# A change to a kernel

A Trainium2 kernel in Tile. Each change is traced through the code before it is run; then its result is given, and at the end why.

## The inputs

From the reference program:

~~~python
D_MODEL = 2048
BATCH = 1
SEQ = 256
DEPTH = 1
HEAD_DIM = 128
N_ATTN_HEADS = 8
ATTN_WIDTH = N_ATTN_HEADS * HEAD_DIM
MOBA_BLOCK = 256
MOBA_TOPK = 3
Q_CHUNK = 32
ROPE_THETA = 10000.0
SSM_WIDTH = D_MODEL // 2
SSM_GROUP = 16
SSM_GROUPS = SSM_WIDTH // SSM_GROUP
SSM_STATE = 64
FFN_HIDDEN = 5632
CONV_WIDTH = 3
N_BRANCHES = 2
N_MOD = 6
IN_WIDTH = 3 * ATTN_WIDTH + SSM_WIDTH + N_BRANCHES * D_MODEL
EPS = 1e-6
NEG_INF = -1e30
kernel_name = 'moba_s5_gated_hybrid_block'
~~~

The reference program's inputs, by name, type and shape:

~~~text
x: float32 [1, 256, 2048]
c: float32 [1, 2048]
positions: int32 [1, 256]
w_mod: float32 [1, 2048, 12288]
b_mod: float32 [1, 12288]
norm1_g: float32 [1, 2048]
w_in: float32 [1, 2048, 8192]
q_norm_g: float32 [1, 128]
k_norm_g: float32 [1, 128]
ssm_lambda_re: float32 [1, 64, 64]
ssm_lambda_im: float32 [1, 64, 64]
ssm_log_dt: float32 [1, 64]
ssm_b_re: float32 [1, 64, 64, 16]
ssm_b_im: float32 [1, 64, 64, 16]
ssm_c_re: float32 [1, 64, 16, 64]
ssm_c_im: float32 [1, 64, 16, 64]
ssm_d: float32 [1, 1024]
w_glu: float32 [1, 1024, 1024]
b_glu: float32 [1, 1024]
w_attn_br: float32 [1, 1024, 2048]
w_ssm_br: float32 [1, 1024, 2048]
w_out: float32 [1, 2048, 2048]
norm2_g: float32 [1, 2048]
w_up: float32 [1, 2048, 11264]
conv_w: float32 [1, 3, 11264]
conv_b: float32 [1, 11264]
w_down: float32 [1, 5632, 2048]
~~~

## The kernel

This version passes the check below. Parts that the changes do not touch are left out, as marked.

~~~python
import math
from contextlib import ExitStack
import numpy as np
import concourse.bass as bass
import concourse.tile as tile
from concourse import mybir
from concourse._compat import with_exitstack
F32 = mybir.dt.float32
F32R = mybir.dt.float32r
BF16 = mybir.dt.bfloat16
I32 = mybir.dt.int32
AF = mybir.ActivationFunctionType
ALU = mybir.AluOpType
AX = mybir.AxisListType
PSUM = bass.MemoryType.PSUM
# ... lines 16 to 18 left out
DH = 128
# ... lines 20 to 23 left out
def _parts(value, bits, n):
    out = []
    for i in range(n - 1):
# ... lines 27 to 29 left out
        out.append(p)
        value -= p
    out.append(float(np.float32(value)))
    return out
@with_exitstack
def block_kernel(ctx: ExitStack, tc: tile.TileContext, I, out):
    nc = tc.nc
    V, A, PE, DMA = nc.vector, nc.scalar, nc.tensor, nc.sync
    const = ctx.enter_context(tc.tile_pool(name="const", bufs=1))
    wp = ctx.enter_context(tc.tile_pool(name="wp", bufs=1))
    act = ctx.enter_context(tc.tile_pool(name="act", bufs=1))
    sm = ctx.enter_context(tc.tile_pool(name="sm", bufs=2))
    ps = ctx.enter_context(tc.tile_pool(name="ps", bufs=1, space=PSUM))
    def mm_tile(shape, name):
        return ps.tile(shape, F32, name=name, tag="mm", bufs=2)
    def bu_tile(shape, name):
        return ps.tile(shape, F32, name=name, tag="bu", bufs=1)
    def py_tile(shape, name):
        return ps.tile(shape, F32, name=name, tag="py", bufs=1)
    def m1_tile(shape, name):
        return ps.tile(shape, F32, name=name, tag="m1", bufs=1)
    def e8(name, dt=F32, shape=(128, 8, 256)):
        return act.tile(list(shape), dt, name=name, tag="e8", bufs=5)
    def pair(kind, c, name, dt=F32R):
        return act.tile([128, 2, 256], dt, name=name, tag=f"{kind}{c}", bufs=1)
    def pairs(kind, c0, n, name):
        tiles = [pair(kind, c, name) for c in range(c0, c0 + n)]
        return lambda k: tiles[k // 2][:, k % 2]
    def head(name, dt=F32):
        return act.tile([128, 256], dt, name=name, tag="head", bufs=16)
    def w4(name, shape, dt=F32):
        if int(np.prod(shape[1:])) > 512:
            return post.tile(list(shape), dt, name=name, tag="w8", bufs=2)
        return sm.tile(list(shape), dt, name=name, tag="w4", bufs=2)
    def wsrc(w, kb, c0):
        return w[kb, c0 // 512]
    CHUNKS = (2, 2, 4, 4, 4)
    EARLY = (2, 1, 1, 1, 1)
    RAW, MRAW, WB, RB = 5, 4, 3, 2
# ... lines 69 to 75 stand in the diff
    place = {"load": 0}
    ring = {"w": lambda: wp.tile([128, 2, 512], F32, name="raw", tag="raw", bufs=RAW)}
    room = {"w": RAW, "mod": MRAW}
    held = {"w": 0, "mod": 0}
    def ring_of(i):
        return "mod" if plan[i][0] == "m" and "mod" in ring else "w"
    def load_next():
        kind, src, _ = plan[place["load"]]
        r = ring_of(place["load"])
        held[r] += 1
        raw = ring[r]()
        if r == "mod" and "lo" in place:
            V.tensor_copy(raw[:, 0, 0:1], place["lo"][:, 0, 0:1].bitcast(F32))
        flat = raw.rearrange("p a b -> p (a b)")
        DMA.dma_start(flat, src)
        loaded.append((raw, r))
# ... lines 92 to 103 left out
    def load_ahead():
        while place["load"] < len(plan):
# ... lines 106 to 109 left out
    def load_until(i):
        while place["load"] <= i and place["load"] < len(plan):
            load_next()
    bg = []
    agenda = {}
    clock = {"step": 0}
    def later(n, fn):
        agenda.setdefault(clock["step"] + n, []).append(fn)
    def spread(g, rate, first=False):
        bg.insert(0 if first else len(bg), [g, rate, 0.0])
    def run_bg():
        for entry in list(bg):
            entry[2] += entry[1]
            while entry[2] >= 1.0:
                entry[2] -= 1.0
                if next(entry[0], None) is None:
                    bg.remove(entry)
                    break
    def take_back(g):
        bg[:] = [entry for entry in bg if entry[0] is not g]
    def drain(g):
        for _ in g:
# ... lines 132 to 134 left out
    def split_hi(i):
        hi = wp.tile([128, 2, 512], F32R, name="whi", tag="whi", bufs=WB)
        A.copy(hi, loaded[i][0])
        hi_lo[i] = [hi, None]
    def split_lo(i):
        lo = wp.tile([128, 2, 512], F32R, name="wlo", tag="wlo", bufs=WB)
# ... lines 141 to 146 left out
    def add_weights(src, fn):
        weights.append(len(plan))
        plan.append(("w", src, fn))
    def add_mod(src, fn):
        plan.append(("m", src, fn))
    def split_ahead(n):
        while done["hi"] <= n + WB - 1 and done["hi"] < len(weights):
# ... lines 154 to 157 left out
    def go(end=None):
        while done["plan"] < (len(plan) if end is None else end):
            i = done["plan"]
            kind, _, fn = plan[i]
# ... lines 162 to 176 left out
    def flush():
        while agenda:
# ... lines 179 to 181 left out
    def chan_block(name, w, c0, kbs, act_hi, act_lo, post, k0=0, w0=None, seed=None, groups=None):
        st = {}
        def step(u, hi, lo):
            if u == 0:
                if groups:
                    st["m"] = []
                    for make, ms in zip((mm_tile, bu_tile, py_tile), groups):
                        part = make([128, len(ms), 256], name)
                        st["m"] += [part[:, i] for i in range(len(ms))]
                else:
                    st["p"] = mm_tile([128, 4, 256], name)
                    st["m"] = [st["p"][:, m] for m in range(4)]
                if seed is not None:
                    src = seed()
                    if isinstance(src, list):
                        for m in range(4):
                            A.copy(st["m"][m], src[m])
# ... lines 199 to 202 left out
            for m in range(4):
                ms = slice(128 * m, 128 * m + 128)
                for k in range(2):
# ... lines 206 to 209 left out
                    PE.matmul(p[m], hi[:, k, ms], act_lo(kk), start=False, stop=False,
                              skip_group_check=True)
# ... lines 212 to 221 left out
    def tok_block(name, w, c0, kbs, act_hi, act_lo, post, k0=0, seed=None):
        st = {}
        def step(u, hi, lo):
# ... lines 225 to 229 left out
            for k in range(2):
                kk = k0 + 2 * u + k
                for t in range(2):
                    ts = slice(128 * t, 128 * t + 128)
                    follow(PE.matmul(p[:, t], act_hi(kk)[:, ts], hi[:, k],
                                     start=u == 0 and k == 0 and seed is None, stop=False,
                                     skip_group_check=True))
                    PE.matmul(p[:, t], act_hi(kk)[:, ts], lo[:, k], start=False, stop=False,
                              skip_group_check=True)
# ... lines 239 to 244 left out
    G = nc.gpsimd
    p0 = const.tile([128, 272], F32, name="p0")
    p1 = const.tile([128, 496], F32, name="p1")
# ... lines 248 to 252 left out
    def take(*shape, dt=F32):
        size = int(np.prod(shape))
        a = scr[:, used[0]:used[0] + size]
        used[0] += size
        assert used[0] <= 2048
        a = a if dt == F32 else a.bitcast(dt)
        if len(shape) == 2:
            a = a.rearrange("p (a b) -> p a b", b=shape[1])
        return a
# ... lines 262 to 265 left out
    cpad = const.tile([128, 16, 32], F32, name="cpad")
# ... lines 267 to 270 left out
    norm1_g, norm2_g, b_mod, ident = p0[:, 16:32], p0[:, 32:48], p0[:, 48:144], p0[:, 144:272]
    ssm_d, b_glu, conv_b = p1[:, 0:8], p1[:, 8:16], p1[:, 16:104]
# ... lines 273 to 278 left out
        for _ in range(3):
# ... lines 280 to 301 left out
        V.tensor_scalar(k, k, RND, None, op0=ALU.subtract)
# ... lines 303 to 310 left out
        V.tensor_scalar(y, y, 1.0, None, op0=ALU.add)
        V.tensor_scalar(k, k, 126.0, 0.0, op0=ALU.add, op1=ALU.max)
        V.tensor_scalar(ki, k, 8388608.0, None, op0=ALU.mult)
        V.tensor_mul(y, y, ki.bitcast(F32))
        V.tensor_scalar(y, y, 2.0, None, op0=ALU.mult)
    def mod_block(part, k0, nk, finish, ps_tile, lag=0):
        st = {}
        n = 128 * nk
        per = 1024 // n
        def step(kb, raw):
            if kb == 0:
                st["p"] = ps_tile([128, n], "modp")
            raw = raw.rearrange("p a b -> p (a b)").rearrange("p (k n) -> p k n", n=n)
            for i in range(per):
                k = per * kb + i
                r0 = 32 * (k % 4)
                mm = PE.matmul(st["p"][r0:r0 + 32], cpad[:, k], raw[:, i], start=k < 4, stop=k >= 12,
                               tile_position=(0, r0))
# ... lines 329 to 331 left out
            if kb == 16 // per - 1:
                rows = sm.tile([128, n], F32, name="rows", tag="rows", bufs=RB)
                A.copy(rows, st["p"])
                if lag:
                    later(lag, lambda: finish(rows))
                else:
                    finish(rows)
        at = 32 * (0, 1, 3, 4).index(part) + 8 * (k0 // 4) + 2 * (k0 % 4)
        parts = [(I["w_m"][at + kb], lambda raw, kb=kb: step(kb, raw)) for kb in range(16 // per)]
        size = max(1, 4 // per)
        return [parts[i:i + size] for i in range(0, len(parts), size)]
    def cols_of(rows, part, k0, nk, dst):
        p = m1_tile([128, nk, 128], "modt")
        for m in range(nk):
            PE.transpose(p[:, m], rows[:, 128 * m:128 * m + 128], ident)
        V.tensor_reduce(dst[:, k0:k0 + nk], p[:, :, 0:128:32], axis=AX.X, op=ALU.add)
        V.tensor_add(dst[:, k0:k0 + nk], dst[:, k0:k0 + nk], b_mod[:, 16 * part + k0:16 * part + k0 + nk])
    def gate_block(part, k0, nk, cb, dst):
        st = {}
        base = 16 * (part // 5)
        def step(k, half, raw):
            flat = raw.rearrange("p a b -> p (a b)")
            if k == 0 and half == 0:
                st["s"] = sm.tile([128, nk, 2], F32, name="gsum", tag="gsum")
                V.tensor_copy(st["s"].rearrange("p a b -> p (a b)"), rb[:, 0:2 * nk])
            sums = st["s"]
            V.scalar_tensor_tensor(flat, flat, 1.0, cb[:, 1024 * half:1024 * half + 1024], op0=ALU.mult,
                                   op1=ALU.mult, accum_out=sums[:, k, half:half + 1])
            if k == nk - 1 and half == 1:
                ks = slice(k0, k0 + nk)
                V.tensor_add(dst[:, ks], sums[:, :, 0], sums[:, :, 1])
                V.tensor_add(dst[:, ks], dst[:, ks], b_mod[:, 16 * part + k0:16 * part + k0 + nk])
        return [[(I["w_g"][base + k0 + k, half], lambda raw, k=k, half=half: step(k, half, raw))]
                for k in range(nk) for half in range(2)]
    def silu_rows(pool):
        cb = pool.tile([128, 2048], F32, name="cb")
        G.dma_start(cb, I["c"].to_broadcast([128, 2048]))
        A.activation(cb, cb, AF.Silu)
# ... lines 370 to 376 left out
    def scale_cols(dst, g, k0, nk):
        s = slice(k0, k0 + nk)
        V.scalar_tensor_tensor(dst[:, s], dst[:, s], 1.0, g[:, s], op0=ALU.add, op1=ALU.mult)
    rb = const.tile([128, 256], F32, name="rb")
    def squares(st, ks, src, lag=0):
        if ks[0] == 0:
            st["p"] = py_tile([128, 256], "sqs")
        sq = w4("sq", (128, len(ks), 256))
        A.activation(sq, src, AF.Square)
        def add():
            for i, k in enumerate(ks):
                r0 = 32 * (k % 4)
                PE.matmul(st["p"][r0:r0 + 32], ones[:, 0:32], sq[:, i], start=k < 4, stop=k >= 12,
                          tile_position=(0, r0))
        if lag:
            later(lag, add)
        else:
            add()
    def norm_rows(st, after=None):
        v2 = sm.tile([128, 2], F32, name="v2", tag="v2", bufs=1)
        r2 = sm.tile([128, 2], F32, name="r2", tag="r2", bufs=1)
        t2 = sm.tile([128, 2], F32, name="t2", tag="t2", bufs=1)
        sqs = w4("sqs", (128, 256))
        V.tensor_copy(sqs, st["p"])
        pv = py_tile([128, 2], "pv")
        for t in range(2):
            PE.matmul(pv[:, t:t + 1], sqs[:, 128 * t:128 * t + 128], ones[:, 0:1], start=True, stop=True)
        V.tensor_scalar(v2, pv, 1.0 / (32 * D), EPS, op0=ALU.mult, op1=ALU.add)
        rsqrt(r2, v2, t2)
        pr = py_tile([128, 256], "pr")
        dg = w4("dg", (128, 2, 128))
        if after is not None:
            V.tensor_copy(dg[:, 0, 0:1], after)
        for t in range(2):
            V.tensor_scalar(dg[:, t], ident, r2[:, t:t + 1], None, op0=ALU.mult)
            PE.matmul(pr[:, 128 * t:128 * t + 128], ones, dg[:, t], start=True, stop=True)
        V.tensor_copy(rb, pr)
    def modulate(c, src, a, sh):
        t = w4("t", (128, 2, 256))
        for i in range(2):
            k = 2 * c + i
            V.scalar_tensor_tensor(t[:, i], src[:, i], a[:, k:k + 1], rb, op0=ALU.mult, op1=ALU.mult)
        HI[c], LO[c] = pair("hi", c, "hi"), pair("lo", c, "lo")
        for i in range(2):
            k = 2 * c + i
            A.activation(HI[c][:, i], t[:, i], AF.Identity, bias=sh[:, k:k + 1])
            V.scalar_tensor_tensor(LO[c][:, i], t[:, i], sh[:, k:k + 1], HI[c][:, i].bitcast(F32),
                                   op0=ALU.add, op1=ALU.subtract)
    def make_h(k0, nk):
        for c in range(k0 // 2, (k0 + nk) // 2):
            modulate(c, xT[c], a1, sh1)
    def mod1(k0, nk):
        def sc(rows):
            cols_of(rows, 1, k0, nk, a1)
            scale_cols(a1, norm1_g, k0, nk)
            place["a1"] = k0
        def sh(rows):
            cols_of(rows, 0, k0, nk, sh1)
            make_h(k0, nk)
        return mod_block(1, k0, nk, sc, m1_tile) + mod_block(0, k0, nk, sh, bu_tile)
    ssm_ctx = ExitStack()
# ... lines 438 to 444 stand in the diff
        pos_i = take(2, dt=I32)
        G.dma_start(pos_i, I["positions"])
        V.tensor_copy(p2[:, 0:1], rb[:, 0:1])
        G.dma_start(p2, I["p2"])
# ... lines 449 to 465 stand in the diff
        while place["a1"] == 0:
            yield 1
        hold(pos[:, 0:1])
        V.tensor_copy(pos, pos_i)
        for h in range(2):
            V.tensor_scalar(ang[:, h], inv, pos[:, h:h + 1], None, op0=ALU.mult)
        yield 1
        yield from reduce_2pi(ang, kk)
        yield 1
        hold(cre[:, 0:1])
        V.tensor_copy(cre, ld)
        yield from exp_exact(den, cre, k, t, ki)
        V.tensor_mul(x, lr, den)
        V.tensor_mul(cos, li, den)
        yield 1
        yield from exp_exact(mag, x, k, t, ki)
        yield 1
        yield from reduce_2pi(cos, k)
        V.tensor_copy(x, cos)
        yield 1
        sincos(cs[0], cs[1], ang, kk)
        sincos(sin, cos, x, k)
# ... lines 488 to 492 left out
        V.tensor_mul(x, mag, cos)
        V.tensor_scalar(x, x, 1.0, None, op0=ALU.subtract)
        V.tensor_mul(k, mag, sin)
        yield 1
        V.tensor_mul(cre, x, lr)
        V.tensor_mul(t, k, li)
        V.tensor_add(cre, cre, t)
        V.tensor_mul(cre, cre, den)
        V.tensor_mul(cim, k, lr)
        V.tensor_mul(t, x, li)
        V.tensor_sub(cim, cim, t)
        V.tensor_mul(cim, cim, den)
        yield 1
        for i in range(2):
            ta = const.tile([128, 2, 128], F32, name=f"ta{i}")
            tb = const.tile([128, 2, 128], F32, name=f"tb{i}")
            ga = gq[:, i:i + 1, 0:64].to_broadcast([128, 2, 64])
            gb = gq[:, i:i + 1, 64:128].to_broadcast([128, 2, 64])
            V.tensor_mul(ta[:, :, 0:64], cs[1], ga)
            V.tensor_mul(ta[:, :, 64:128], cs[1], gb)
            V.scalar_tensor_tensor(tb[:, :, 0:64], cs[0], -1.0, gb, op0=ALU.mult, op1=ALU.mult)
            V.tensor_mul(tb[:, :, 64:128], cs[0], ga)
# ... lines 515 to 532 stand in the diff
                V.tensor_mul(t0, c[:, :, 0:n], bc)
                V.tensor_mul(t1, s[:, :, 0:n], bs)
                V.tensor_sub(c[:, :, n:2 * n], t0, t1)
                yield 1
                V.tensor_mul(t0, c[:, :, 0:n], bs)
                V.tensor_mul(t1, s[:, :, 0:n], bc)
                V.tensor_add(s[:, :, n:2 * n], t0, t1)
# ... lines 540 to 681 stand in the diff
        s16 = sm.tile([128, 2, 8], F32, name="s16", tag="s16", bufs=1)
        r16 = rq if i == 0 else sm.tile([128, 2, 8], F32, name="r16", tag="r16", bufs=1)
        t16 = sm.tile([128, 2, 8], F32, name="t16", tag="t16", bufs=1)
        r4 = raw.rearrange("p t (h d) -> p t h d", d=128)
        junk = w4("junk", (128, 128))
        for t in range(2):
            for h in range(8):
                A.activation(junk, r4[:, t, h], AF.Square, accum_out=s16[:, t, h:h + 1])
        yield 1
        V.tensor_scalar(s16, s16, 1.0 / DH, EPS, op0=ALU.mult, op1=ALU.add)
        rsqrt(r16, s16, t16)
        if i == 0:
            V.tensor_scalar(rq, rq, DH ** -0.5, None, op0=ALU.mult)
        yield 1
        lo, hi = slice(0, 64), slice(64, 128)
        for b in range(2):
            bt = lambda a, s: a[:, :, None, s].to_broadcast([128, 2, 2, s.stop - s.start])
            for hs in (slice(4 * b, 4 * b + 2), slice(4 * b + 2, 4 * b + 4)):
                qb = w4("qb", (128, 2, 2, 128))
                V.tensor_mul(qb[:, :, :, lo], r4[:, :, hs, hi], bt(tb, lo))
                V.tensor_mul(qb[:, :, :, hi], r4[:, :, hs, lo], bt(tb, hi))
                V.tensor_mul(r4[:, :, hs], r4[:, :, hs], bt(ta, slice(0, 128)))
                V.tensor_add(r4[:, :, hs], r4[:, :, hs], qb)
                yield 1
            if i == 1:
                for t in range(2):
                    for h in range(4 * b, 4 * b + 4):
                        A.activation(r4[:, t, h], r4[:, t, h], AF.Copy, scale=r16[:, t, h:h + 1])
            yield 1
            for c in range(2):
                pt = m1_tile([128, 2, 256], "qt")
                for h in range(2):
                    for t in range(2):
                        PE.transpose(pt[:, h, 128 * t:128 * t + 128], r4[:, t, 4 * b + 2 * c + h], ident)
                for h in range(2):
                    dst.append(head("qkT"))
                    A.copy(dst[-1], pt[:, h])
                yield 1
    def attention(qT, kT, v, ya):
        cut = (slice(0, 128), slice(128, 384))
        for h in range(H):
            sc = m1_tile([128, 384], "sc")
            PE.matmul(sc[:, 0:128], qT[h][:, 0:128], kT[h][:, 0:128], start=True, stop=False)
            PE.matmul(sc[:, 0:128], ident_b, mask_b, start=False, stop=True)
            PE.matmul(sc[:, 128:384], qT[h][:, 128:256], kT[h], start=True, stop=False)
            PE.matmul(sc[:, 256:384], ident_b, mask_b, start=False, stop=True)
# ... lines 728 to 733 left out
            V.scalar_tensor_tensor(mx, mx, -1.0, rq[:, :, h], op0=ALU.mult, op1=ALU.mult)
            for t in range(2):
                A.activation(e[:, cut[t]], sc[:, cut[t]], AF.Exp, bias=mx[:, t:t + 1],
# ... lines 737 to 739 left out
            for t in range(2):
                A.activation(e[:, cut[t]], e[:, cut[t]], AF.Copy, scale=l[:, t:t + 1])
# ... lines 742 to 744 left out
            for i in range(3):
                PE.transpose(pt[:, 128 * i:128 * i + 128], e[:, 128 * i:128 * i + 128], ident)
            et = w4("et", (128, 384))
            A.copy(et, pt)
# ... lines 749 to 751 left out
            hs = slice(128 * h, 128 * h + 128)
            PE.matmul(po, v[:, 0, hs], et[:, 0:256], start=True, stop=False)
            PE.matmul(po[:, 128:256], v[:, 1, hs], et[:, 256:384], start=False, stop=True)
            ya[0].append(head("yhi", F32R))
            ya[1].append(head("ylo", F32R))
            A.copy(ya[0][h], po)
# ... lines 758 to 761 left out
    def with_mods(add, n):
        before, wb = len(plan), len(weights)
        add()
# ... lines 765 to 767 left out
        for item in items:
            weights.append(len(plan))
            plan.append(item)
            place["mod"] = place.get("mod", 0.0) + n
            while mods and place["mod"] >= len(mods[0]):
# ... lines 773 to 779 left out
    def all_mods():
        while mods:
# ... lines 782 to 785 left out
    for nk in CHUNKS:
        chunks.append((k0, nk))
# ... lines 788 to 800 left out
    spread(set_gen, R_SET)
    w_in = I["w_in"]
    accs = {}
    sums = {}
# ... lines 805 to 808 left out
    def gather(key, b, c, p, seeded):
        if c == 0 and b == 0:
            accs[key] = e8(key, shape=(128, 2048))
        if key == "u":
            p = p.rearrange("p a b -> p (a b)")
        if c == 0 or seeded:
            A.copy(part(key, b), p)
# ... lines 816 to 819 left out
    gens = {}
    def finished(key):
        if key == "u":
            uT = accs["u"].rearrange("p (c n) -> p c n", c=8)
            gens["uT"] = uT
            gens["scan"] = ssm_scan(uT)
            spread(gens["scan"], R_SCAN)
        if key == "k":
            gens["kT"] = []
            gens["kf"] = qk_finish(accs["k"].rearrange("p (t n) -> p t n", t=2), 1, gens["kT"])
            spread(gens["kf"], R_QK, True)
        if key == "q":
            drain(gens["kf"])
            gens["qT"] = []
            gens["qf"] = qk_finish(accs["q"].rearrange("p (t n) -> p t n", t=2), 0, gens["qT"])
            spread(gens["qf"], R_QK, True)
        if key == "v":
            def attn():
                yield from gens["qf"]
                gens["ya"] = [[], []]
                yield from attention(gens["qT"], gens["kT"], accs["v"].rearrange("p (t n) -> p t n", t=2),
                                     gens["ya"])
            take_back(gens["qf"])
            gens["attn"] = attn()
            spread(gens["attn"], R_ATT, True)
    def mod2(j):
        lag = int(j < 3)
        def sc(rows):
            cols_of(rows, 4, 4 * j, 4, a2)
            scale_cols(a2, norm2_g, 4 * j, 4)
        return (mod_block(4, 4 * j, 4, sc, m1_tile, lag)
                + mod_block(3, 4 * j, 4, lambda rows: cols_of(rows, 3, 4 * j, 4, sh2),
                            m1_tile if j < 3 else bu_tile, lag))
    sig_s = [None, None]
    def sig_post(b, p):
        if b % 2 == 0:
            sig_s[b // 2] = e8("sig_s")
        A.activation(sig_s[b // 2][:, 4 * (b % 2):4 * (b % 2) + 4], p, AF.Sigmoid)
    def keep(b, p):
        if b not in sums:
            sums[b] = [head("gsum") for m in range(4)]
        for m in range(4):
            A.copy(sums[b][m], p[:, m])
    cols = {"u": 3072, "k": 1024, "q": 0, "v": 2048}
    last = len(chunks) - 1
    for c, (k0, nk) in enumerate(chunks):
# ... lines 866 to 873 left out
        for key in "ukgqv" if c == last else "ukqvg":
            for b in range(2 if key != "g" else EARLY[c]):
                def add():
# ... lines 877 to 886 left out
                with_mods(add, rate)
# ... lines 888 to 894 left out
    del mods[len(mods) - LATE:]
    w_a, w_s, w_glu = I["w_attn_br"], I["w_ssm_br"], I["w_glu"]
    def ga_post(b, p):
        if b % 2 == 0:
            mA[b // 2] = e8("mA")
        A.activation(mA[b // 2][:, 4 * (b % 2):4 * (b % 2) + 4], p, AF.Sigmoid)
    def pa_post(b, p):
        ms = slice(4 * (b % 2), 4 * (b % 2) + 4)
        V.tensor_mul(mA[b // 2][:, ms], mA[b // 2][:, ms], p)
    split = {}
    def two_parts(names, k, src):
        A.copy(split[names[0]](k), src)
        V.tensor_sub(split[names[1]](k), src, split[names[0]](k).bitcast(F32))
    uT = gens["uT"]
    for b in range(EARLY[last], 4):
        d = sum(nk for nk, n in zip(CHUNKS, EARLY) if b < n)
# ... lines 911 to 919 stand in the diff
        go()
    drain(gens["attn"])
    ya = gens["ya"]
    for b in range(4):
        with_mods(lambda: chan_block("pap", w_a, 512 * b, 4, lambda k: ya[0][k], lambda k: ya[1][k],
                                     lambda p, b=b: pa_post(b, p)), R_PAP)
        go()
    flush()
    drain(gens["scan"])
    split["yh"], split["yl"] = pairs("hi", 0, 4, "yh"), pairs("hi", 4, 4, "yl")
    for ct in range(8):
        two_parts(("yh", "yl"), ct, uT[:, ct])
    ssm_ctx.close()
    post = ctx.enter_context(tc.tile_pool(name="post", bufs=1))
    ring["mod"] = lambda: post.tile([128, 2, 512], F32, name="mraw", tag="mraw", bufs=MRAW)
    split["sh"], split["sl"] = pairs("lo", 0, 4, "ysh"), pairs("lo", 4, 4, "ysl")
    cb = silu_rows(post)
    def glu_post(b, p):
        sg4 = w4("sg", (128, 4, 256))
        for m in range(4):
            ct = 4 * b + m
            sg = sg4[:, m]
            A.activation(sg, p[:, m], AF.Sigmoid, bias=b_glu[:, ct:ct + 1])
            V.tensor_mul(sg, sg, uT[:, ct])
            two_parts(("sh", "sl"), ct, sg)
    rest, mods[:] = list(mods), []
    parts = [m for j in range(4) for m in gate_block(2, 4 * j, 4, cb, g1)]
    while parts or rest:
# ... lines 948 to 950 left out
    def pp_post(b, p):
# ... lines 952 to 955 left out
        ms = slice(4 * (b % 2), 4 * (b % 2) + 4)
# ... lines 957 to 959 left out
        for m in range(4) if b < 2 else ():
            split.update(mh=merged["h0"], ml=merged["l0"])
            two_parts(("mh", "ml"), 4 * b + m, t[:, m])
        if b >= 2:
            A.copy(merged["h1"][:, ms], t)
# ... lines 965 to 968 left out
    def load_x(i):
        if i % 2 == 0:
            x2.append(e8("x2"))
        s = slice(4 * (i % 2), 4 * (i % 2) + 4)
        G.dma_start(x2[i // 2][:, s].rearrange("p (c a) n -> p c (a n)", a=2),
# ... lines 974 to 981 left out
    for i, n in enumerate(X_AT):
        agenda.setdefault(base + n, []).append(lambda i=i: load_x(i))
    go()
    st2 = {}
    def out_post(b, p, ms=(0, 1, 2, 3)):
        for m in ms:
            k = 4 * b + m
            V.scalar_tensor_tensor(x2[k // 8][:, k % 8], p[m] if len(ms) < 4 else p[:, m], g1[:, k:k + 1],
                                   x2[k // 8][:, k % 8], op0=ALU.mult, op1=ALU.add)
# ... lines 991 to 1007 left out
    def conv(p, dst, m, ct):
        A.activation(dst, p[:, m], AF.Identity, bias=conv_b[:, ct:ct + 1], scale=conv_w[:, 2, ct:ct + 1])
        V.scalar_tensor_tensor(dst[:, 1:256], p[:, m, 0:255], conv_w[:, 1, ct:ct + 1], dst[:, 1:256],
                               op0=ALU.mult, op1=ALU.add)
        V.scalar_tensor_tensor(dst[:, 2:256], p[:, m, 0:254], conv_w[:, 0, ct:ct + 1], dst[:, 2:256],
                               op0=ALU.mult, op1=ALU.add)
    gates, gx = {}, {}
    def gate_post(j, p):
        gates[j] = post.tile([128, 4, 256], F32, name="gate", tag="gate", bufs=2)
        for m in range(4):
            conv(p, gates[j][:, m], m, 44 + 4 * j + m)
            A.activation(gates[j][:, m], gates[j][:, m], AF.Silu)
    def val_post(j, n, p):
        val = post.tile([128, 4, 256], F32, name="val", tag="val", bufs=1)
        if n in (3, 4):
            rows = [[head("gh", F32R), head("gl", F32R)] for m in range(4)]
            gx[j] = lambda i, m: rows[m][i]
# ... lines 1025 to 1027 left out
        for m in range(4):
            conv(p, val[:, m], m, 4 * j + m)
            V.tensor_mul(val[:, m], val[:, m], gates[j][:, m])
            A.copy(gx[j](0, m), val[:, m])
            V.tensor_sub(gx[j](1, m), val[:, m], gx[j](0, m).bitcast(F32))
    osrc = out.rearrange("(k p) n -> p k n", p=128)
    def down_post(hf, b, p, ms=(0, 1, 2, 3)):
        for m in ms:
            k = 4 * b + m
            xk = x2[k // 8][:, k % 8]
            V.scalar_tensor_tensor(xk, p[m] if len(ms) < 4 else p[:, m], g2[:, k:k + 1], xk,
                                   op0=ALU.mult, op1=ALU.add)
# ... lines 1040 to 1053 left out
    for hf, (j0, j1) in enumerate(((0, 6), (6, 11))):
# ... lines 1055 to 1065 left out
def arrange(inputs):
    a = {n: np.asarray(v) for n, v in inputs.items()}
    cols = lambda v: v.reshape(-1, 128).T
    states = lambda v: v.reshape(32, 128).T
    every = lambda v: np.broadcast_to(v.reshape(1, -1), (128, v.size))
    tri = np.where(np.arange(128)[None, :] <= np.arange(128)[:, None], 0.0, NEG)
    half = DH // 2
    inv = 10000.0 ** (-np.arange(half) / half)
    pack = lambda parts: np.ascontiguousarray(np.concatenate([p.astype(np.float32) for p in parts], axis=1))
    tiles = lambda w: w.reshape(w.shape[0] // 256, 2, 128, -1, 512).transpose(0, 3, 2, 1, 4)
    w_mod = a["w_mod"][0].reshape(D, 6, D)
    w_m = []
    for part in (0, 1, 3, 4):
        w = w_mod[:, part]
        t = tiles(w).swapaxes(0, 1).reshape(4, 8, 128, 1024)
        if part < 2:
# ... lines 1082 to 1094 stand in the diff
        "c": a["c"],
        "positions": a["positions"].reshape(2, 128).T,
        "w_m": np.concatenate(w_m),
        "w_g": np.concatenate([w_mod[:, 2].T, w_mod[:, 5].T]).reshape(32, 128, 2, 1024).swapaxes(1, 2),
        "p0": pack([cols(a["c"]), cols(a["norm1_g"]), cols(a["norm2_g"]), cols(a["b_mod"]), np.eye(128)]),
        "p1": pack([cols(a["ssm_d"]), cols(a["b_glu"]), cols(a["conv_b"]),
                    *(cols(a["conv_w"][0, i]) for i in range(3)), tri]),
        "p2": pack([states(a["ssm_lambda_re"]), states(a["ssm_lambda_im"]),
# ... lines 1103 to 1110 stand in the diff
        given[n] = tiles(w).reshape(w.shape[0] // 256, w.shape[1] // 512, 128, 1024)
    return {n: np.ascontiguousarray(v) for n, v in given.items()}
def kernel(**inputs):
    import concourse.bacc as _bacc
    from concourse.bass_utils import run_bass_kernel_spmd as _run
    nc = _bacc.Bacc("TRN2", target_bir_lowering=False, num_devices=1)
    arrays, aps = {}, {}
    for name, a in arrange(inputs).items():
        arrays[f"in_{name}_dram"] = a
        aps[name] = nc.dram_tensor(f"in_{name}_dram", a.shape, mybir.dt.from_np(a.dtype),
                                   kind="ExternalInput").ap()
    out = nc.dram_tensor("out_0_dram", (D, S), F32, kind="ExternalOutput").ap()
    with tile.TileContext(nc) as tc:
        block_kernel(tc, aps, out)
    r = _run(nc, [arrays], core_ids=[0])
    return np.ascontiguousarray(r.results[0]["out_0_dram"].T).reshape(1, S, D)
~~~

## The check

Each version is built for the chip and then run in the instruction-level simulator with its race detector on. The run must end, and the outputs must be finite and agree with the reference within bounds. A version can fail by a data race, a semaphore race, a deadlock, NaN or inf, wrong values, a read of memory that it has not written, or a refusal by the build. The simulator fills memory that was never written with NaN and refuses most reads of bytes that still belong to an earlier tile. Tile gives a tile its slot at its first write; tiles of one tag take their slots in the order in which the code first writes them, while other ready work may be reordered; a deadlock over slots is found when the kernel is built.

## Change 1, to the kernel above

~~~diff
--- before.py
+++ after.py
@@ -69,7 +69,7 @@
     FIRST = 2
     LATE = 4
     X_AT = (12, 17, 26, 30)
-    R_SET, R_SCAN, R_SCAN2, R_QK, R_ATT = 0.9, 0.95, 1.6, 2.0, 2.2
+    R_SET, R_SCAN, R_QK, R_ATT = 0.9, 1.05, 2.0, 2.2
     R_LAST, R_GAP, R_PAP, R_GLU, R_PPP, R_OUT, R_FFN = 1.0, 1.3, 1.3, 0.6, 0.4, 0.9, 0.34
     plan = []
     loaded = []
@@ -438,7 +438,7 @@
     sp = ssm_ctx.enter_context(tc.tile_pool(name="ssm", bufs=1))
     Z = {}
     def s4(name, shape=(128, 2, 2, 256)):
-        return sp.tile(list(shape), F32, name=name, tag="s4", bufs=6)
+        return sp.tile(list(shape), F32, name=name, tag="s4", bufs=3)
     def setup():
         def hold(elem):
             V.tensor_copy(elem, a1[:, place["a1"]:place["a1"] + 1])
@@ -449,17 +449,13 @@
         lr, li, ld = p2[:, 0:32], p2[:, 32:64], p2[:, 64:96]
         gq = p2[:, 96:352].rearrange("p (i n) -> p i n", i=2)
         inv = p2[:, 352:416]
-        mag = sp.tile([128, 32], F32, name="z_mag")
-        Z["mag"] = mag
+        mag = take(32)
         x, k, cos, sin, t, cre, cim, den = (take(32) for _ in range(8))
         ki = take(32, dt=I32)
         pos = take(2)
         ang, kk = take(2, 64), take(2, 64)
         cs = [take(2, 64) for i in range(2)]
         bt = s4("bt", (128, 2, 16, 32))
-        b12 = s4("b12", (128, 2, 16, 32))
-        Z["cre"] = sp.tile([128, 8, 128], F32, name="z_c0")
-        Z["cim"] = sp.tile([128, 8, 128], F32, name="z_c1")
         hold(bt[:, 0, 0, 0:1])
         G.dma_start(bt, I["ssm_b"])
         yield 1
@@ -515,18 +511,18 @@
             Z["tab", i] = (ta, tb)
             yield 1
         pw = take(2, 32)
-        tw = [take(32, 8), take(32, 8)]
+        tw = [s4("tw", (128, 32, 32)) for i in range(2)]
         def square():
             t0, t1 = tw[0][:, :, 0], tw[1][:, :, 0]
             V.tensor_mul(t0, pw[:, 0], pw[:, 0])
             V.tensor_mul(t1, pw[:, 1], pw[:, 1])
             V.scalar_tensor_tensor(pw[:, 1], pw[:, 0], 2.0, pw[:, 1], op0=ALU.mult, op1=ALU.mult)
             V.tensor_sub(pw[:, 0], t0, t1)
-        def table(c, s):
+        def table(c, s, size):
             V.memset(c[:, :, 0], 1.0)
             V.memset(s[:, :, 0], 0.0)
             n = 1
-            while n < 16:
+            while n < size:
                 t0, t1 = tw[0][:, :, 0:n], tw[1][:, :, 0:n]
                 bc = pw[:, 0, :, None].to_broadcast([128, 32, n])
                 bs = pw[:, 1, :, None].to_broadcast([128, 32, n])
@@ -540,142 +536,174 @@
                 square()
                 n *= 2
                 yield 1
-        for n in ("rc", "rs", "ns", "gc", "gs"):
-            Z[n] = sp.tile([128, 32, 16], F32, name="z_" + n)
-        Z["m16"] = sp.tile([128, 32], F32, name="z_m16")
+        lam = sp.tile([128, 2, 2, 32], F32, name="z_lam")
+        m2 = sp.tile([128, 32], F32, name="z_m2")
+        over = sp.tile([128, 2, 32], F32, name="z_over")
+        rot = sp.tile([128, 2, 32, 64], F32, name="z_rot")
+        Z.update(lam=lam, m2=m2, over=over, rot=rot)
         hold(pw[:, 0, 0:1])
         V.tensor_copy(pw[:, 0], cos)
         V.tensor_copy(pw[:, 1], sin)
-        yield from table(Z["rc"], Z["rs"])
-        hold(Z["gc"][:, 0, 1:2])
-        yield from table(Z["gc"], Z["gs"])
-        V.tensor_scalar(Z["ns"], Z["rs"], -1.0, None, op0=ALU.mult)
-        m16 = Z["m16"]
-        V.tensor_mul(m16, mag, mag)
-        for _ in range(3):
-            V.tensor_mul(m16, m16, m16)
-        yield 1
-        for dst, n in ((p1, "p1"), (Z["cre"], "c_re"), (Z["cim"], "c_im")):
+        hold(lam[:, 0, 0, 0:1])
+        V.tensor_mul(lam[:, 0, 0], mag, cos)
+        V.tensor_mul(lam[:, 1, 0], mag, sin)
+        V.tensor_mul(m2, mag, mag)
+        square()
+        for i in range(2):
+            V.tensor_mul(lam[:, i, 1], m2, pw[:, i])
+        yield 1
+        yield from table(rot[:, 0], rot[:, 1], 64)
+        for i in range(2):
+            V.tensor_mul(over[:, i], m2, pw[:, i])
+        yield 1
+        cc = sp.tile([128, 2, 32, 16], F32, name="z_c")
+        for dst, n in ((p1, "p1"), (cc[:, 0], "c_re"), (cc[:, 1], "c_im")):
             hold(dst[:, 0, 0:1] if n != "p1" else dst[:, 0:1])
             G.dma_start(dst, I[n])
         A.copy(ident_b, ident)
         A.copy(mask_b, mask)
+        A.mul(cc[:, 1], cc[:, 1], -1.0)
         crb = cre[:, None, :].to_broadcast([128, 16, 32])
         cib = cim[:, None, :].to_broadcast([128, 16, 32])
-        Z["b"] = []
-        bx2 = [s4("bx", (128, 32, 2, 16)) for i in range(2)]
-        for bx in bx2:
-            G.memset(bx, 0.0)
-        hold(b12[:, 0, 0, 0:1])
+        bb = sp.tile([128, 2, 16, 32], F32, name="z_b")
+        b2 = s4("b2", (128, 16, 32))
+        Z.update(b=bb, c=cc)
+        hold(bb[:, 0, 0, 0:1])
         for i in range(2):
-            b1, b2 = b12[:, 0], b12[:, 1]
-            V.tensor_mul(b1, bt[:, i], crb)
+            V.tensor_mul(bb[:, i], bt[:, i], crb)
             V.tensor_mul(b2, bt[:, 1 - i], cib)
             if i == 0:
-                V.tensor_sub(b1, b1, b2)
+                V.tensor_sub(bb[:, i], bb[:, i], b2)
             else:
-                V.tensor_add(b1, b1, b2)
-            bx = bx2[i]
-            for g in range(2):
-                gs = slice(64 * g, 64 * g + 64)
-                V.tensor_scalar(bx[gs, :, g], b1[gs].rearrange("p h t -> p t h"), 1.0 - 2.0 * i, None,
-                                op0=ALU.mult)
-            yield 1
-        for i in range(2):
-            dst = sp.tile([128, 8, 128], F32, name=f"z_b{i}")
-            for q in range(2):
-                p = py_tile([128, 4, 128], "bxp")
-                for m in range(4):
-                    t = 4 * (4 * q + m)
-                    PE.transpose(p[:, m], bx2[i][:, t:t + 4].rearrange("p a b c -> p (a b c)"), ident)
-                A.copy(dst[:, 4 * q:4 * q + 4], p)
-                yield 1
-            Z["b"].append(dst)
+                V.tensor_add(bb[:, i], bb[:, i], b2)
+            yield 1
     def ssm_scan(u):
+        rot, lam, bb, cc = Z["rot"], Z["lam"], Z["b"], Z["c"]
+        bpad = sp.tile([128, 2, 2, 4, 2, 16], F32, name="bpad")
+        cpad = [sp.tile([128, 2, 3, 4, 2, 16], F32, name=f"cpad{i}") for i in range(2)]
+        blocks = [sp.tile([128, 2, 128], F32, name=f"blocks{i}") for i in range(2)]
+        dec = sp.tile([128, 2, 4, 64], F32, name="dec")
+        for z in (bpad, *cpad, *blocks, dec):
+            G.memset(z, 0.0)
+        bflat = bpad.rearrange("p s i t g h -> p s i (t g h)")
+        halves = [slice(64 * g, 64 * g + 64) for g in range(2)]
         st = {}
-        kept = {}
-        def enter(n):
-            ct, b = divmod(n, 2)
-            st["bu"] = bu_tile([128, 2, 2, 256], "bu")
-            for t in range(2):
-                r0 = 64 * b + 32 * t
-                for i in range(2):
-                    PE.matmul(st["bu"][:, t, i], Z["b"][i][r0:r0 + 32, ct], u[r0:r0 + 32, ct],
-                              start=True, stop=True, tile_position=(r0, 0))
-        def leave(ct):
-            st["py"] = py = py_tile([128, 256], "py")
-            for j, (cn, half, i) in enumerate((("cre", 0, 0), ("cre", 1, 1), ("cim", 1, 0), ("cim", 0, 1))):
-                for b in range(2):
-                    for t in range(2):
-                        r0 = 64 * b + 32 * t
-                        PE.matmul(py[r0:r0 + 32], Z[cn][:, ct, r0:r0 + 32], kept[2 * ct + b][half][:, t, i],
-                                  start=j == 0, stop=j == 3, tile_position=(0, r0))
+        def prepare(ct):
+            tt = slice(4 * ct, 4 * ct + 4)
+            cp, kb = cpad[ct % 2], blocks[ct % 2]
+            for g, gs in enumerate(halves):
+                A.copy(bpad[gs, 1, :, :, g], bb[gs, :, :, tt].rearrange("p i h t -> p i t h"))
+                A.copy(cp[gs, :, 0, :, g], cc[gs, :, tt])
+            n1, n2 = (sp.tile([128, 2, 16, 4], F32, name="n" + k, tag="n" + k) for k in "12")
+            for n, i in ((n1, 0), (n2, 1)):
+                V.tensor_mul(n.rearrange("p i h t -> p (i h) t"), bb[:, :, :, tt].rearrange("p i h t -> p (i h) t"),
+                             lam[:, i, 0, None, tt].to_broadcast([128, 32, 4]))
+            turn = lambda a: a.rearrange("p h t -> p t h")
+            for g, gs in enumerate(halves):
+                V.tensor_sub(bpad[gs, 0, 0, :, g], turn(n1[gs, 0]), turn(n2[gs, 1]))
+                V.tensor_add(bpad[gs, 0, 1, :, g], turn(n1[gs, 1]), turn(n2[gs, 0]))
+            yield 1
+            for i in range(2):
+                q1, q2 = (sp.tile([128, 2, 4, 16], F32, name="q" + k, tag="q" + k) for k in "12")
+                for q, j in ((q1, 0), (q2, 1)):
+                    V.tensor_mul(q, cc[:, i ^ j, None, tt].to_broadcast([128, 2, 4, 16]),
+                                 lam[:, j, :, tt, None].to_broadcast([128, 2, 4, 16]))
+                for g, gs in enumerate(halves):
+                    (V.tensor_sub if i else V.tensor_add)(cp[gs, i, 1:3, :, g], q1[gs], q2[gs])
+            yield 1
+            zp = py_tile([128, 4, 128], "zp")
+            for j in range(4):
+                PE.transpose(zp[:, j], bflat[:, j // 2, j % 2], ident)
+            zt = sp.tile([128, 2, 2, 128], F32, name="zt", tag="zt", bufs=2)
+            A.copy(zt.rearrange("p s i n -> p (s i) n"), zp)
+            yield 1
+            kp = py_tile([128, 2, 32], "kp")
+            for i in range(2):
+                for t in range(4):
+                    PE.matmul(kp[32 * t:32 * t + 32], bflat[:, 1, i, 32 * t:32 * t + 32],
+                              cp[:, i, 0:2, t].rearrange("p a g h -> p a (g h)"),
+                              start=i == 0, stop=i == 1, skip_group_check=True, tile_position=(0, 32 * t))
+            for t in range(4):
+                ts = slice(32 * t, 32 * t + 32)
+                A.copy(kb[ts, :, ts], kp[ts])
+            yield 1
+            st["x"] = x = bu_tile([128, 2, 4, 128], "bu")
+            u2 = u[:, ct].rearrange("p (c s) -> p s c", s=2)
+            for t0 in (0, 2):
+                for s in range(2):
+                    for i in range(2):
+                        for t in (t0, t0 + 1):
+                            j, ts = i ^ (t % 2), slice(32 * t, 32 * t + 32)
+                            PE.matmul(x[:, j, t], zt[ts, s, j], u2[ts, s],
+                                      start=t0 == 0 and s == 0 and i == 0, stop=t0 == 2 and s == 1 and i == 1,
+                                      skip_group_check=True, tile_position=(32 * t, 0))
+        def leave(ct, w):
+            cp, kb = cpad[ct % 2], blocks[ct % 2]
+            st["py"] = y = py_tile([128, 2, 128], "py")
+            u2 = u[:, ct].rearrange("p (c s) -> p s c", s=2)
+            PE.matmul(y, kb[:, 0], u2, start=True, stop=False, skip_group_check=True)
+            PE.matmul(y[:, 1], kb[:, 1], u2[:, 0], start=False, stop=False, skip_group_check=True)
+            for h in range(2):
+                n = 64 - h
+                for s in range(2):
+                    for i in range(2):
+                        for t in range(4):
+                            ts = slice(32 * t, 32 * t + 32)
+                            PE.matmul(y[ts, s, 64 * h + 1:64 * h + 1 + n],
+                                      cp[:, i, s + 1, t].rearrange("p g h -> p (g h)"), w[:, h, i, t, 0:n],
+                                      start=False, stop=h + s + i == 3, skip_group_check=True,
+                                      tile_position=(0, 32 * t))
         def finish(ct):
-            V.scalar_tensor_tensor(u[:, ct], u[:, ct], ssm_d[:, ct:ct + 1], st["py"],
+            ut = u[:, ct].rearrange("p (c s) -> p c s", s=2)
+            V.scalar_tensor_tensor(ut, ut, ssm_d[:, ct:ct + 1], st["py"].rearrange("p s c -> p c s"),
                                    op0=ALU.mult, op1=ALU.add)
             A.activation(u[:, ct], u[:, ct], AF.Gelu_apprx_tanh)
-        four = lambda a: a.rearrange("p t i (c s) -> p t (i c) s", s=16)
-        flat = lambda a: a.rearrange("p t i n -> p (t i n)")
-        half = lambda a, i: a[:, :, i].rearrange("p t (c s) -> p t c s", s=16)
-        ends = lambda a: a.rearrange("p t i (c s) -> p i t c s", s=16)
-        dec = sp.tile([128, 1024], F32, name="dec")
-        dec4 = dec.rearrange("p (t r s) -> p t r s", t=2, s=16)
-        G.memset(dec, 0.0)
-        enter(0)
-        yield 1
-        for n in range(16):
-            tt = slice(2 * n, 2 * n + 2)
-            bu = st["bu"]
-            w, x = kept[n] = [s4("w"), s4("x")]
-            A.copy(dec4[:, :, :, 1:16], Z["mag"][:, tt, None, None].to_broadcast([128, 2, 32, 15]))
-            full = lambda a: Z[a][:, tt, None, :].to_broadcast([128, 2, 32, 16])
-            tab = lambda a: Z[a][:, tt, None, :].to_broadcast([128, 2, 16, 16])
-            def scan(dst):
-                V.tensor_tensor_scan(flat(dst), dec, flat(w), 0.0, op0=ALU.mult, op1=ALU.add)
-            V.tensor_mul(four(w), four(bu), full("rc"))
-            V.tensor_mul(half(x, 0), half(bu, 1), tab("ns"))
-            V.tensor_mul(half(x, 1), half(bu, 0), tab("rs"))
-            yield 1
-            if n and n % 2 == 0:
-                leave(n // 2 - 1)
-            if n < 15:
-                enter(n + 1)
-            V.tensor_add(w, w, x)
-            yield 1
-            scan(x)
-            e = ends(x)[:, :, :, :, 15]
-            f1, f2, f3 = (sp.tile([128, 2, 2, 16], F32, name="f" + k, tag="f" + k, bufs=1) for k in "123")
-            g = lambda a: Z[a][:, None, tt, :].to_broadcast([128, 2, 2, 16])
-            V.tensor_mul(f1, e, g("gc"))
-            V.tensor_mul(f2, e, g("gs"))
+        yield from prepare(0)
+        for ct in range(8):
+            tt = slice(4 * ct, 4 * ct + 4)
+            x = st["x"]
+            shape = (128, 2, 2, 4, 64)
+            w, r = s4("w", shape), s4("r", shape)
+            A.copy(dec[:, :, :, 1:64], Z["m2"][:, None, tt, None].to_broadcast([128, 2, 4, 63]))
+            cos, sin = rot[:, 0, tt], rot[:, 1, tt]
+            both = lambda a: a[:, None].to_broadcast([128, 2, 4, 64])
+            pairs_of = lambda a: a.rearrange("p h t c -> p h (t c)")
+            for i in range(2):
+                V.tensor_mul(r[:, :, i], x[:, 1 - i].rearrange("p t (h c) -> p h t c", h=2), both(sin))
+            for h in range(2):
+                V.tensor_mul(w[:, h], x[:, :, :, 64 * h:64 * h + 64], both(cos))
+            for i in range(2):
+                wi, ri = pairs_of(w[:, :, i]), pairs_of(r[:, :, i])
+                (V.tensor_sub if i else V.tensor_add)(wi, wi, ri)
+            yield 1
+            flat = lambda a: a.rearrange("p i t c -> p (i t c)")
+            def scan(h):
+                V.tensor_tensor_scan(flat(w[:, h]), flat(dec), flat(w[:, h]), 0.0, op0=ALU.mult, op1=ALU.add)
+            scan(0)
+            f1, f2 = (sp.tile([128, 2, 4], F32, name="f" + k, tag="f" + k) for k in "12")
+            for f, i in ((f1, 0), (f2, 1)):
+                V.tensor_mul(f, w[:, 0, :, :, 63], Z["over"][:, i, None, tt].to_broadcast([128, 2, 4]))
             V.tensor_sub(f1[:, 0], f1[:, 0], f2[:, 1])
             V.tensor_add(f1[:, 1], f1[:, 1], f2[:, 0])
-            for t in range(2):
-                m16 = Z["m16"][:, 2 * n + t:2 * n + t + 1].to_broadcast([128, 16])
-                for i in range(2):
-                    V.tensor_tensor_scan(f2[:, i, t], m16, f1[:, i, t], 0.0, op0=ALU.mult, op1=ALU.add)
-            yield 1
-            V.tensor_mul(f2, f2, Z["mag"][:, None, tt, None].to_broadcast([128, 2, 2, 16]))
-            gm = lambda a: Z[a][:, None, tt, 1:16].to_broadcast([128, 2, 2, 15])
-            V.tensor_mul(f1[:, :, :, 0:15], f2[:, :, :, 0:15], gm("gc"))
-            V.tensor_mul(f3[:, :, :, 0:15], f2[:, :, :, 0:15], gm("gs"))
-            V.tensor_add(f1[:, 0, :, 0:15], f1[:, 0, :, 0:15], f3[:, 1, :, 0:15])
-            V.tensor_sub(f1[:, 1, :, 0:15], f1[:, 1, :, 0:15], f3[:, 0, :, 0:15])
-            w0 = ends(w)[:, :, :, 1:16, 0]
-            V.tensor_add(w0, w0, f1[:, :, :, 0:15])
-            if n and n % 2 == 0:
-                finish(n // 2 - 1)
-            yield 1
-            scan(w)
-            yield 1
-            V.tensor_mul(half(x, 0), half(w, 0), tab("ns"))
-            V.tensor_mul(half(x, 1), half(w, 1), tab("rs"))
-            V.tensor_mul(four(w), four(w), full("rc"))
-            yield 1
-        yield 1
-        leave(7)
-        yield 1
-        finish(7)
+            V.tensor_add(w[:, 1, :, :, 0], w[:, 1, :, :, 0], f1)
+            yield 1
+            scan(1)
+            yield 1
+            sflat = sin.rearrange("p t c -> p (t c)")[:, None].to_broadcast([128, 2, 256])
+            V.scalar_tensor_tensor(pairs_of(r[:, :, 0]), pairs_of(w[:, :, 1]), -1.0, sflat,
+                                   op0=ALU.mult, op1=ALU.mult)
+            V.tensor_mul(pairs_of(r[:, :, 1]), pairs_of(w[:, :, 0]), sflat)
+            w4v, r4v = (a.rearrange("p h i t c -> p (h i) (t c)") for a in (w, r))
+            V.tensor_mul(w4v, w4v, cos.rearrange("p t c -> p (t c)")[:, None].to_broadcast([128, 4, 256]))
+            yield 1
+            V.tensor_add(w4v, w4v, r4v)
+            yield 1
+            if ct < 7:
+                yield from prepare(ct + 1)
+            leave(ct, w)
+            yield 1
+            yield 1
+            finish(ct)
     rq = sm.tile([128, 2, 8], F32, name="rq", tag="rq", bufs=1)
     def qk_finish(raw, i, dst):
         ta, tb = Z["tab", i]
@@ -911,9 +939,6 @@
         chan_block("gsp", w_in, 6144 + 512 * b, 8 - d // 2, h_hi, h_lo, lambda p, b=b: sig_post(b, p), k0=d,
                    seed=(lambda b=b: sums[b]) if d else None)
     go()
-    for entry in bg:
-        if entry[0] is gens["scan"]:
-            entry[1] = R_SCAN2
     for b in range(4):
         with_mods(lambda: chan_block("gap", w_in, 4096 + 512 * b, 8, h_hi, h_lo, lambda p, b=b: ga_post(b, p)),
                   R_GAP if b else 0.0)
@@ -1082,13 +1107,9 @@
             pairs = w[:, 0:512].reshape(4, 4, 128, 2, 256).transpose(3, 0, 2, 1, 4)
             t = np.concatenate([pairs.reshape(1, 8, 128, 1024), t[1:]])
         w_m.append(t.reshape(32, 128, 1024))
-    c_pad = []
+    c_of = []
     for n in ("ssm_c_re", "ssm_c_im"):
-        c = a[n].reshape(8, 8, 16, 64)
-        z = np.zeros((2, 64, 8, 8, 16), np.float32)
-        for d in range(2):
-            z[d, :, :, d::2] = c[:, d::2].transpose(3, 0, 1, 2)
-        c_pad.append(z.reshape(128, 8, 128))
+        c_of.append(a[n].reshape(32, 2, 16, 64).transpose(1, 3, 0, 2).reshape(128, 32, 16))
     b = np.stack([a[n].reshape(32, 2, 64, 16) for n in ("ssm_b_re", "ssm_b_im")])
     given = {
         "xT": a["x"].reshape(S, 8, 2, 128).transpose(1, 3, 2, 0).reshape(8, 128, 512),
@@ -1103,8 +1124,8 @@
                     np.repeat(a["ssm_log_dt"].reshape(32, 2), 64, axis=1).T,
                     every(a["q_norm_g"]), every(a["k_norm_g"]), every(inv)]),
         "ssm_b": b.transpose(2, 3, 0, 4, 1).reshape(128, 2, 16, 32),
-        "c_re": c_pad[0],
-        "c_im": c_pad[1],
+        "c_re": c_of[0],
+        "c_im": c_of[1],
     }
     for n in _WEIGHTS:
         w = a[n][0]
~~~

### Trace

1. Hunks in order.
 - Rates: `R_SCAN2` goes, `R_SCAN` becomes 1.05.
 - Tag `s4` drops from 6 to 3 slots.
 - `mag` moves to `take`; `b12` and the `z_c0`/`z_c1` tiles go.
 - `tw` becomes two `s4` tiles and `table` gets a size.
 - Setup builds `lam`, `m2`, `over`, `rot`, `cc`, `bb`, `b2`.
 - `ssm_scan` is rewritten over pairs of tokens. It uses PSUM tags `bu` (2 banks) and `py` (1 bank), new SBUF tiles `bpad`, `cpad0/1`, `blocks0/1`, `n`, `q`, `zt`, and reshaped `dec` and `f`.
 - The rate bump is removed.
 - `arrange` emits `c_re`/`c_im` as [128, 32, 16].

2. Space in pool `ssm`, bytes per partition.
 - Before: s4 24576, mag 128, z_b 8192, z_c 8192, five tables 10240, m16 128, dec 4096, f 768. Total 56320.
 - After: s4 12288, lam 512, m2 128, over 256, rot 16384, cc 4096, bb 4096, bpad 2048, cpad 6144, blocks 2048, dec 2048, n 1024, q 1024, zt 4096, f 64. Total 56256.
 - The pool shrinks by 64 bytes. In `scr`, 32 floats are added and 512 removed. No refusal for space.

3. Can three `s4` slots lock up? First writes run bt, tw0, tw1, b2, then w, r per ct.
 - b2 is fourth, and `V.tensor_mul(b2, bt[:, 1 - i], cib)` reads bt, so b2 cannot have bt's slot. The last use of tw is the final `square()` of `table`, ahead of b2 in code, and slots come from a free pool, so b2 takes a tw slot.
 - For ct=0, w and r need two slots; tw, b2 and bt are all finished. For ct=1, w takes the third slot, and r takes the old r's, free after `V.tensor_add(w4v, w4v, r4v)`. w(0) is freed by `leave(0, w)`, which precedes w(1) in code. No cycle.

4. Tables. `pw` starts as (cos, sin) and `square()` gives angle 2θ.
 - `lam[:, i, 0]` is λ and `lam[:, i, 1]` is m2·e^{2iθ} = λ².
 - `table(..., 64)` runs n = 1, 2, 4, 8, 16, 32. The scratch slice at n=32 is 0:32, the full `tw` width; columns 32:64 are written last.
 - The six squarings leave pw at 128θ, so `over` = m2·e^{128iθ}.
 - Columns of `tw` are always written before being read. Nothing stays unwritten.

5. Layout of B and C. `ssm_b` is [g·state, re/im, h, t], matching `bb`. The C transpose (1, 3, 0, 2) gives [g·state, t, h], 32·2·16·64 elements. Channel = 32t + 16g + h, so `ct` covers t = 4ct..4ct+3. `cc[:, 1]` is negated after its DMA. Consistent.

6. `prepare`, ct=0, tt = 0:4.
 - `bpad[.., 1]` is B. `bpad[.., 0]` is λB: real n1[0] − n2[1], imaginary n1[1] + n2[0].
 - For i=0, q1 + q2 = Cre·λre − Cim·λim. For i=1, q1 − q2 = −Cim·λre − Cre·λim = −Im(Cλ). Both match the convention of `cc`.
 - The unwritten off-group halves come from `G.memset(z, 0.0)`, and later cts rewrite only the same cells.
 - Each VectorE operand pair starts at 0 or both at 64, so no quadrants are mixed. GpSimd touches only SBUF. Free dimensions are at most three, apart from memsets over whole contiguous tiles.

7. `zp` holds transposes j = 2s + i in exactly one bank (4·128 floats). `kp` runs i=0 over four column tiles, then i=1. Each t has its own quadrant, and the Trainium skill's PSUM page clears bits per bank and quadrant, so no start clears another group. `kb[ts, :, ts]` receives CB and CλB as diagonal blocks.

8. `x` is [128, 2, 4, 128]: index j is one 2 KiB bank. First trips at t0=0, s=0:
 - (i0,t0) → bank 0, start; (i0,t1) → bank 1, start; (i1,t0) → bank 1, overwrite on clear bits; (i1,t1) → bank 0, overwrite.
 - s=1 adds to all four. At t0=2 the slices of t=2, 3 have clear bits, so s=0 overwrites and s=1 adds. The last trip stops both banks. The sums are right in program order.

9. Does that order collide? The row tile is `tile_position=(32 * t, 0)`, so bank 1 gets row tile 1 and then row tile 0 as consecutive matmuls. The page warns that different row tiles may not access one bank at the same time, and Tile gives two TensorE writes only queue order.
 - The removed `enter` kept each row tile in its own bank; this code does not.
 - The XOR sends the pair that starts together, (i, t0) and (i, t0+1), to different banks. The next matmul on row tile 0 must follow that tile's previous matmul, so any overlap is the brief tail of the other tile.
 - Matmuls are stated to start and complete in program order, yet with overlap between row tiles. No printed line excludes a short collision on silicon. Whether the simulator reports it is not determined. This stays open.

10. The recurrence. z_c = λ²z_{c−1} + λB·u_{2c} + B·u_{2c+1}.
 - The input rotation is by e^{−2iθc}: re = cos·xre + sin·xim, im = cos·xim − sin·xre, as the add and sub give.
 - `dec[..., 0]` is zero from the memset, so each (i, t) run of 64 restarts.
 - Half 1 gets `over`·w63 at its first element, which is λ²z_63. The output turn is re = cos·wre − sin·wim, im = cos·wim + sin·wre. Correct.
 - `scan` is in place with identical addresses, not a shifted overlap.

11. `leave`, ct=0. `y` starts over the whole bank with CB·u; `y[:, 1]` adds CλB·u_{2c}.
 - h=0 writes columns 1..64 from w 0..63. h=1 writes 65..127 from w 0..62, with n=63. cp index s+1 supplies λ or λ².
 - Column 0 has no earlier state. All bits are set by the first matmul, so later ones add. These are column tiles, which may share a bank.

12. Reuse across cts. `prepare(ct + 1)` writes `cpad[1]`, `blocks[1]` while `leave(0)` uses index 0. At ct=7 prepare is skipped and `leave(7)` uses index 1.
 - The order on `py` is zp, kp, y, then finish; zp and kp are evacuated inside prepare.
 - On `bu`, x(ct+1) waits only for the rotation reads of x(ct), earlier in code. No background `modp` uses `bu` while the scan runs, so no cycle appears.
 - `finish(ct)` overwrites `u[:, ct]` after the matmuls that read it; prepare(ct+1) reads another ct.

13. Removed names. The printed scan uses none of `gc`, `ns`, `m16`, `Z["mag"]`. The rate loop was the printed user of `R_SCAN2`. Setup yields fall from 23 to 16 in the changed part, so setup is not later relative to the scan. `drain(gens["scan"])` still precedes the split of `uT` and `ssm_ctx.close()`. The start of the scan relative to setup's end is in left-out lines.

14. Weighing. Algebra, slots, space and PSUM bits all close. The riskiest access is the x matmul group, where row tiles share a bank: sums close by the start flags, and the pair that starts together is kept apart by `j, ts = i ^ (t % 2), ...`. A bank conflict is possible but not shown as certain; a pass is the likelier end, with B behind it.

Verdict before the run: it passes the check (chance of passing: 70 in 100).

### Result

The version failed with a data race.

~~~text
PsumBankConflict: PSUM bank conflict (core 0): PE WRITE(bu_2593) and the earlier PE WRITE(bu_2593) both use PSUM bank 3, partitions 0-31, and nothing orders them: the earlier instruction is PE instruction #1310 and engine PE is only synchronized with PE instructions through #1254. PSUM collision: two Tensor Engine matmuls from different row tiles (stationary operands at SBUF partitions 32 and 0, tiling mode 32x128) write the same PSUM bank quadrant (partitions 0-127 and 0-127) without ordering. The PE array runs different row tiles of one tiling mode concurrently; on trn2 this is NRT error 1004 (PSUM_COLLISION) at 4 or more fp32 columns per matmul and silently wrong sums at 1-2 columns.
Prior Instruction I-2595 :  PE Matmult out=[dt.float32@bu_2593_set+640:[[1024, 128], [1, 128]]] in=[dt.float32@u_333_set+65536:[[2048, 32], [2, 128]], dt.float32@zt_2483_set+16512:[[512, 32], [1, 128]]] start_tensor_calc=True stop_tensor_calc=False tile_size=(32, 128) tile_position=(32, 0) 
Current Instruction I-2596 :  PE Matmult out=[dt.float32@bu_2593_set+512:[[1024, 128], [1, 128]]] in=[dt.float32@u_333_set:[[2048, 32], [2, 128]], dt.float32@zt_2483_set+128:[[512, 32], [1, 128]]] start_tensor_calc=False stop_tensor_calc=False tile_size=(32, 128) tile_position=(0, 0) 
~~~

## Trying a fix

Step 9 found this. I-2595 is its `(i0,t1)` at position (32, 0) and I-2596 its `(i1,t0)` at (0, 0), both in bank 1 of `x`, bank 3 of the core. A repair gives live row tiles separate banks and waits before reusing one, as the removed `enter` did.

~~~diff
--- before.py
+++ after.py
@@ -589,4 +589,14 @@
         halves = [slice(64 * g, 64 * g + 64) for g in range(2)]
         st = {}
+        def enter(ct, b):
+            st["x"] = x = bu_tile([128, 2, 4, 128], "bu")
+            u2 = u[:, ct].rearrange("p (c s) -> p s c", s=2)
+            for i in range(2):
+                for s in range(2):
+                    for t in range(2):
+                        r0 = 64 * b + 32 * t
+                        PE.matmul(x[:, t, i], st["zt"][r0:r0 + 32, s, i], u2[r0:r0 + 32, s],
+                                  start=s == 0, stop=s == 1, skip_group_check=True,
+                                  tile_position=(r0, 0))
         def prepare(ct):
             tt = slice(4 * ct, 4 * ct + 4)
@@ -615,5 +625,5 @@
             for j in range(4):
                 PE.transpose(zp[:, j], bflat[:, j // 2, j % 2], ident)
-            zt = sp.tile([128, 2, 2, 128], F32, name="zt", tag="zt", bufs=2)
+            st["zt"] = zt = sp.tile([128, 2, 2, 128], F32, name="zt", tag="zt", bufs=2)
             A.copy(zt.rearrange("p s i n -> p (s i) n"), zp)
             yield 1
@@ -628,14 +638,5 @@
                 A.copy(kb[ts, :, ts], kp[ts])
             yield 1
-            st["x"] = x = bu_tile([128, 2, 4, 128], "bu")
-            u2 = u[:, ct].rearrange("p (c s) -> p s c", s=2)
-            for t0 in (0, 2):
-                for s in range(2):
-                    for i in range(2):
-                        for t in (t0, t0 + 1):
-                            j, ts = i ^ (t % 2), slice(32 * t, 32 * t + 32)
-                            PE.matmul(x[:, j, t], zt[ts, s, j], u2[ts, s],
-                                      start=t0 == 0 and s == 0 and i == 0, stop=t0 == 2 and s == 1 and i == 1,
-                                      skip_group_check=True, tile_position=(32 * t, 0))
+            enter(ct, 0)
         def leave(ct, w):
             cp, kb = cpad[ct % 2], blocks[ct % 2]
@@ -662,15 +663,20 @@
         for ct in range(8):
             tt = slice(4 * ct, 4 * ct + 4)
-            x = st["x"]
             shape = (128, 2, 2, 4, 64)
             w, r = s4("w", shape), s4("r", shape)
             A.copy(dec[:, :, :, 1:64], Z["m2"][:, None, tt, None].to_broadcast([128, 2, 4, 63]))
             cos, sin = rot[:, 0, tt], rot[:, 1, tt]
-            both = lambda a: a[:, None].to_broadcast([128, 2, 4, 64])
+            both = lambda a: a[:, None].to_broadcast([128, 2, 2, 64])
             pairs_of = lambda a: a.rearrange("p h t c -> p h (t c)")
-            for i in range(2):
-                V.tensor_mul(r[:, :, i], x[:, 1 - i].rearrange("p t (h c) -> p h t c", h=2), both(sin))
-            for h in range(2):
-                V.tensor_mul(w[:, h], x[:, :, :, 64 * h:64 * h + 64], both(cos))
+            for b in range(2):
+                if b:
+                    enter(ct, 1)
+                x, tb = st["x"], slice(2 * b, 2 * b + 2)
+                for i in range(2):
+                    V.tensor_mul(r[:, :, i, tb], x[:, :, 1 - i].rearrange("p t (h c) -> p h t c", h=2),
+                                 both(sin[:, tb]))
+                for h in range(2):
+                    V.tensor_mul(w[:, h, :, tb], x[:, :, 0:2, 64 * h:64 * h + 64].rearrange("p t i c -> p i t c"),
+                                 both(cos[:, tb]))
             for i in range(2):
                 wi, ri = pairs_of(w[:, :, i]), pairs_of(r[:, :, i])
~~~

Each `bu` tile now holds two row tiles, one per bank. The second tile waits for the VectorE reads of the first, which follow its matmuls. Each real or imaginary sum is complete before the next start flag in its bank. PSUM and SBUF totals stay the same. The remaining risks are slot order and a later fault that the early stop hid. Chance of passing: 82 in 100.

The patched version passed the check.

The run confirms that one row tile per bank, with the second `enter` behind the VectorE reads of the first, closes the fault and hides no second one; it was not run on a chip. The rule asks only that the first tile's matmuls be finished; the wait here also covers VectorE's reads of them, because the one `bu` slot is reused. The two-token scan stays. Given up is filling all four row tiles before any rotation: PE now waits for VectorE once inside each `ct`. The new order of `i` and `s` was not tested alone.

## Why change 1 failed

The rule that decides is on the Trainium skill's PSUM page: different row tiles may not access one bank at the same time, and software must order them. PE queue order is not enough. Each matmul writes 128 fp32 columns, so a chip would be harmed too, with error 1004. Before the change `st["bu"][:, t, i]` gave each row tile its own bank, and a new `bu` tile waited for the readers of the last.

The trace in hindsight. Step 9 reached the right pair of matmuls and named the rule, then discounted it. It said that any overlap is "the brief tail of the other tile" and left the question open. That estimate fits only a row tile that must wait for its own previous matmul, and the rule makes no exception for a brief overlap. At the step from `t0 = 0` to `t0 = 2` the estimate is false: (s=1, i=1, t=1) and then (s=0, i=0, t=2) both write bank 0, and row tile 64 has no earlier matmul of the group to follow. The Trainium skill's TensorE page has different row tiles start about 4 ns apart and run concurrently, so those two 128-column streams can overlap almost wholly, and in-order completion does not stop that.

Step 14 leaned on `j, ts = i ^ (t % 2), slice(32 * t, 32 * t + 32)` when it made a pass the likelier end. That line separates only the two matmuls of one pair, as step 8's own list shows. The patched version instead gives each row tile a bank by `t` alone. Step 3 also has the order of first writes wrong: in each `ct` the code writes `r` before `w`, so its account of which slot each takes at ct=1 does not follow. There is still no cycle, since `r(0)` and the third slot are free by then. Recounted, step 2's totals of 56320 and 56256 bytes and step 13's yields hold.

To carry over. When small-K matmuls are packed into row tiles, list the bank and row tile of each successive matmul across the inner-loop boundaries too, and treat two row tiles of one tiling mode writing one bank quadrant without a wait or an explicit drain as a collision, since PE queue order does not separate them.
